# A change to a kernel

A Trainium2 kernel in raw Bass. Each change is traced through the code before it is run; then its result is given, and at the end why.

## The inputs

From the reference program:

~~~python
D_MODEL = 2048
BATCH = 1
SEQ = 256
DEPTH = 1
CHUNK = 64
EPS = 1e-6
POOL_WIDTH = 1024
POOL_WINDOWS = (2, 4, 8, 16)
N_POOL_GROUPS = 4
POOL_GROUP = POOL_WIDTH // N_POOL_GROUPS
N_Q_HEADS = 16
N_KV_HEADS = 4
HEAD_DIM = 64
ATTN_WIDTH = N_Q_HEADS * HEAD_DIM
KV_WIDTH = N_KV_HEADS * HEAD_DIM
WINDOW = 128
WINDOW_CHUNKS = WINDOW // CHUNK
CONV_WIDTH = 1024
CONV_KERNEL = 31
N_BRANCHES = 3
IN_SPLITS = (POOL_WIDTH, POOL_WIDTH, ATTN_WIDTH, KV_WIDTH, KV_WIDTH, ATTN_WIDTH,
             CONV_WIDTH, CONV_WIDTH, CONV_WIDTH, N_BRANCHES * D_MODEL)
IN_WIDTH = 2 * POOL_WIDTH + 2 * ATTN_WIDTH + 2 * KV_WIDTH + 3 * CONV_WIDTH + N_BRANCHES * D_MODEL
kernel_name = "hybrid_pool_swa_conformer_parallel"
_drawn_inputs = setup_inputs
def setup_inputs(seed: int = 0) -> dict:
    key = jax.random.key(seed)
    ks = jax.random.split(key, 20)
    f32 = jnp.float32
    def nrm(k, shape, scale):
        return jax.random.normal(k, shape, f32) * scale
    L, D = DEPTH, D_MODEL
    return {
        "x": nrm(ks[0], (BATCH, SEQ, D), 1.0),
        "c": nrm(ks[1], (BATCH, D), 1.0),
        "norm_g": 1.0 + nrm(ks[2], (L, D), 0.05),
        "w_ada": nrm(ks[3], (L, D, 3 * D), 0.5 * D ** -0.5),
        "b_ada": nrm(ks[4], (L, 3 * D), 0.01),
        "w_in": nrm(ks[5], (L, D, IN_WIDTH), D ** -0.5),
        "pool_w": nrm(ks[6], (L, N_POOL_GROUPS, POOL_GROUP, POOL_GROUP), POOL_GROUP ** -0.5),
        "pool_scale": 1.0 + nrm(ks[7], (L, POOL_WIDTH), 0.1),
        "attn_sink": nrm(ks[8], (L, N_Q_HEADS), 1.0),
        "conv_dw": nrm(ks[9], (L, CONV_KERNEL, CONV_WIDTH), CONV_KERNEL ** -0.5),
        "conv_dw_b": nrm(ks[10], (L, CONV_WIDTH), 0.01),
        "conv_ln_g": 1.0 + nrm(ks[11], (L, CONV_WIDTH), 0.05),
        "conv_ln_b": nrm(ks[12], (L, CONV_WIDTH), 0.01),
        "conv_pw": nrm(ks[13], (L, CONV_WIDTH, CONV_WIDTH), CONV_WIDTH ** -0.5),
        "w_branch_pool": nrm(ks[14], (L, POOL_WIDTH, D), POOL_WIDTH ** -0.5),
        "w_branch_attn": nrm(ks[15], (L, ATTN_WIDTH, D), ATTN_WIDTH ** -0.5),
        "w_branch_conv": nrm(ks[16], (L, CONV_WIDTH, D), CONV_WIDTH ** -0.5),
        "w_out": nrm(ks[17], (L, D, D), D ** -0.5),
        "final_g": 1.0 + nrm(ks[18], (D,), 0.05),
    }
def setup_inputs(seed=0):
    import zlib
    import numpy as np
    out = dict(_drawn_inputs(seed))
    spreads = {}
    factors = {'norm_g': 6.072,
     'b_ada': 8.0,
     'pool_scale': 5.814,
     'attn_sink': 8.0,
     'conv_dw_b': 64.0,
     'conv_ln_g': 49.522,
     'conv_ln_b': 200.0}
    for name, (base, spread) in spreads.items():
        noise = np.random.default_rng([zlib.crc32(name.encode()), seed]).standard_normal(out[name].shape)
        drawn = base * np.exp(spread * noise) if base else spread * noise
        out[name] = __import__('jax').numpy.asarray(drawn.astype(out[name].dtype))
    for name, factor in factors.items():
        out[name] = (out[name] * factor).astype(out[name].dtype)
    return out
~~~

## The kernel

This version passes the check below. Parts that the changes do not touch are left out, as marked.

~~~python
import concourse.bass as bass
from concourse import mybir
from contextlib import ExitStack
P = 128
D_MODEL, SEQ = 2048, 256
TH = SEQ // P
KT = D_MODEL // P
COLS = 512
PK = 4
RING = 4
EPS = 1e-6
BRANCH = 1024
BT = BRANCH // P
TAPS = 31
HEADS, KV_HEADS, HEAD_DIM = 16, 4, 64
GROUP = HEADS // KV_HEADS
CHUNK = 64
WINDOWS = (2, 4, 8, 16)
PAD = 16
SLOT = TAPS - 1 + SEQ
COL_POOL_U, COL_POOL_Z, COL_Q, COL_KV, COL_ATTN_Z = 0, 1024, 2048, 3072, 3584
COL_CONV_A, COL_CONV_B, COL_CONV_Z, COL_GATES = 4608, 5632, 6656, 7680
MASKED = -1e30
V_NORM_G, V_B_ADA, V_POOL_SCALE, V_DW_B, V_LN_G, V_LN_B, V_ROWS = 0, 16, 64, 72, 80, 88, 96
CHUNKS = [("a0", 4), ("b0", 4), ("a1", 4), ("b1", 4), ("u0", 4), ("u1", 4), ("zp0", 4), ("zp1", 4),
# ... lines 26 to 30 left out
OPEN = ("a0", "b0", "a1", "b1", "u0", "u1", "zp0")
QUARTERS = 4
WIDTH = len(OPEN)
OPENING = WIDTH * QUARTERS
STAY = 2
NUM, CHUNK_OF, END = {}, {}, {}
# ... lines 37 to 46 left out
M_END = _m
LOADS = [(_kind, 0, _i) for _kind in ("scale", "shift") for _i in range(4)]
# ... lines 49 to 53 left out
GATE_AFTER = (112, 113, 115, 116, 118, 119, 121, 122, 124, 125, 127, 128, 130, 131, 133, 134)
# ... lines 55 to 58 left out
LOAD_OF = {load: g for g, load in enumerate(LOADS)}
RAWS = 6
SLOT_OF, BEFORE = [], []
_last = {_s: -1 for _s in range(RAWS)}
for _g in range(len(LOADS)):
# ... lines 64 to 66 left out
    _last[_s] = _g
def load_of(m):
    return LOAD_OF["weights", m, 0]
def landed(g):
    return 16 * sum(s == SLOT_OF[g] for s in SLOT_OF[:g + 1])
def shifts(g):
    return sum(load[0] == "shift" for load in LOADS[:g + 1])
def raws(g):
    return g + 1 - shifts(g)
TAPS_AT = {m: 4 for m in range(26, 88)}
QUAD = 32
def program(nc, a, out):
    F32 = mybir.dt.float32
    F32R = mybir.dt.float32r
    ALU = mybir.AluOpType
    ACT = mybir.ActivationFunctionType
    AX = mybir.AxisListType.X
    SHARE = 1280
    base = 16512
    KB = 1024
    def at(name, shape, dt, offset):
        return nc.alloc_sbuf_tensor_at(name, shape, dt, offset=base + offset)
    act_h = at("act_h", [P, KT, SEQ], F32R, 0)
    act_l = at("act_l", [P, KT, SEQ], F32R, 16 * KB)
    wh = at("wh", [P, RING, PK, COLS], F32R, 32 * KB)
    wl = at("wl", [P, RING, PK, COLS], F32R, 64 * KB)
    raw = [at(f"raw{s}", [P, PK, COLS], F32, offset * KB) for s, offset in enumerate((96, 104, 112, 120, 128, 184))]
# ... lines 94 to 98 left out
    shift_rows = at("shift_rows", [P, COLS], F32, 178 * KB)
# ... lines 100 to 132 left out
    x_res = at("x_res", [P, TH, D_MODEL], F32, 128 * KB)
# ... lines 134 to 138 left out
    vec = at("vec", [P, V_ROWS], F32, 201 * KB)
# ... lines 140 to 151 left out
    mod_scale = small[:, 52:56]
# ... lines 153 to 159 left out
    out_rstd = small[:, 88:90]
# ... lines 161 to 164 left out
    with ctx:
        def bank(name, shape):
            return ctx.enter_context(nc.psum_tensor(name, shape, F32))
        def sem(name):
            return ctx.enter_context(nc.semaphore(name))
        acc = [bank("acc_even", [P, TH, COLS]), bank("acc_odd", [P, TH, COLS])]
        pa = bank("side_a", [P, 2 * COLS])
        pb = bank("side_b", [P, 2 * COLS])
# ... lines 173 to 178 left out
        stored = sem("stored")
        loaded = [sem(f"loaded_{s}") for s in range(RAWS)]
        high_done = sem("high_done")
        raw_done = sem("raw_done")
        shift_done = sem("shift_done")
        used = sem("used")
        acc_free = [sem("acc_even_free"), sem("acc_odd_free")]
        pool_chain, dve_chain = sem("pool_chain"), sem("dve_chain")
        ident_ready, consts_ready, pads_ready = sem("ident_ready"), sem("consts_ready"), sem("pads_ready")
        counts_ready = sem("counts_ready")
        vec_t, vec_ready, c_ready = sem("vec_transposed"), sem("vec_ready"), sem("c_ready")
        c_spread = sem("c_spread")
        first_loaded, first_high, first_low = sem("first_half_loaded"), sem("first_half_high"), sem("first_half_low")
        part_copied, part_added, part_done = sem("part_copied"), sem("part_added"), sem("part_done")
        part_silu = sem("part_silu")
        var_ready, root_ready = sem("var_ready"), sem("root_ready")
        x_squared, x_scaled = sem("x_squared"), sem("x_scaled")
        x_t, x_copied = sem("x_transposed"), sem("x_copied")
        shift_copied = sem("shift_copied")
        mod_t, mod_ready = sem("mod_transposed"), sem("mod_ready")
        h_full, h_high, h_ready = sem("h_full"), sem("h_high"), sem("h_ready")
# ... lines 200 to 217 left out
        out_ready, out_high = sem("out_ready"), sem("out_high_half_ready")
# ... lines 219 to 226 left out
        out_rows = out[0].rearrange("(h p) n -> p h n", p=P)
        SOURCE = {"a0": (w_in, COL_CONV_A), "a1": (w_in, COL_CONV_A + COLS), "b0": (w_in, COL_CONV_B),
# ... lines 229 to 241 left out
        def freed(name):
            return acc_free[NUM[name] % 2], NUM[name] // 2 + 1
        def sums_of(name):
            return acc[NUM[name] % 2] if name in NUM else pa_tok
        PARTS = WIDTH - STAY
        part_banks = [pa[:, 0:COLS], pa[:, COLS:2 * COLS], pb[:, COLS:2 * COLS]]
        def part_turn(m, h):
            return 2 * (PARTS * (m // WIDTH) + m % WIDTH - STAY) + h
        def scale_columns(q):
            return pb[:, 1:1 + PK] if q else pb[:, COLS:COLS + PK]
        def x_side(b):
            return acc[b % 2][:, :, :].rearrange("p h (t s) -> p (h t) s", s=SEQ)
        UNITS = 2 * KV_HEADS
        PAIRS = GROUP // 2
        def unit_pair(u):
            return u // 4
        def unit_heads(u):
            for n in range(GROUP):
                j = n // PAIRS
                yield n, j, 2 * unit_pair(u) + j, PAIRS * (u // 2 % 2) + n % PAIRS
        def score_step(u):
            return 71 + 2 * u
        @block.sync
        def _(sp):
            sp.dma_start(c_in, a["c"][0].rearrange("(p k) -> p k", k=KT)).then_inc(c_loaded, 16)
            for g, (kind, q, i) in enumerate(LOADS):
                if g == 1:
                    for h in range(TH):
                        sp.dma_start(x_tok[:, h, :], x_rows[:, h, :]).then_inc(x_loaded[h], 16)
                before = BEFORE[g]
                if before >= 0 and LOADS[before][0] == "shift":
                    sp.wait_ge(shift_done, shifts(before))
                elif before >= 0:
                    sp.wait_ge(raw_done, raws(before))
                if kind == "weights":
                    name, piece, _ = CHUNK_OF[q]
                    w, col = SOURCE[name]
                    k0 = PK * piece
                else:
                    w, k0 = w_ada, PK * i
                    col = COLS * q + {"shift": 0, "scale": D_MODEL, "gate": 2 * D_MODEL}[kind]
                first = 0
                if g == load_of(0):
                    first = PK // 2
                    sp.dma_start(raw[SLOT_OF[g]][:, 0:first, :], w[:, k0:k0 + first, col:col + COLS]
                                 ).then_inc(first_loaded, 16)
                sp.dma_start(raw[SLOT_OF[g]][:, first:PK, :], w[:, k0 + first:k0 + PK, col:col + COLS]
                             ).then_inc(loaded[SLOT_OF[g]], 16)
            for h in range(TH):
                sp.wait_ge(out_ready, h + 1)
                sp.dma_start(out_rows[:, h, 0:SHARE], x_res[:, h, 0:SHARE]).then_inc(stored, 16)
            sp.wait_ge(stored, 16 * 2 * TH)
        @block.gpsimd
        def _(pool):
            count = [0]
            def chained(ins):
                count[0] += 1
                ins.then_inc(pool_chain, 1)
                pool.wait_ge(pool_chain, count[0])
            chained(nc.gpsimd.memset(ident[:, :], 0.0))
            nc.gpsimd.affine_select(out=ident[:, :], in_=ident[:, :], compare_op=ALU.not_equal, fill=1.0,
                                    base=0, pattern=[[-1, P]], channel_multiplier=1).then_inc(ident_ready, 1)
            for row, name, rows in ((V_NORM_G, "norm_g", 16), (V_B_ADA, "b_ada", 48),
                                    (V_POOL_SCALE, "pool_scale", 8), (V_DW_B, "conv_dw_b", 8),
                                    (V_LN_G, "conv_ln_g", 8), (V_LN_B, "conv_ln_b", 8)):
                pool.dma_start(vec_rows[row:row + rows, :], a[name][0].rearrange("(r p) -> r p", p=P)
                               ).then_inc(vec_loaded, 16)
            tap_view = a["conv_dw"][0].rearrange("k (t c) -> (k t) c", c=P)
            for i in range(2):
                pool.dma_start(tap_rows[0:124, i, :], tap_view[124 * i:124 * (i + 1), :]).then_inc(tap_loaded, 16)
            pool.dma_start(sinks, a["attn_sink"][0, :].partition_broadcast(P)).then_inc(sink_loaded, 16)
            nc.gpsimd.iota(inv_count[:, 3, :], pattern=[[1, PAD]], base=1, channel_multiplier=0,
                           allow_small_or_imprecise_dtypes=True).then_inc(counts_ready, 1)
            nc.gpsimd.memset(ones[:, :], 1.0)
            chained(nc.gpsimd.memset(mask[:, :], 0.0))
            nc.gpsimd.memset(mask[0:CHUNK, CHUNK:P], MASKED)
            nc.gpsimd.memset(mask[0:CHUNK, P + 3 * CHUNK:P + 4 * CHUNK], MASKED)
            nc.gpsimd.memset(mask[CHUNK:P, P:P + CHUNK], MASKED).then_inc(consts_ready, 1)
            pool.wait_ge(h_ready, KT)
            pool.dma_start(pool_w[:, :, :, :], a["pool_w"][0].rearrange("g (k p) n -> p g k n", p=P)
                           ).then_inc(pool_w_loaded, 16)
            nc.gpsimd.memset(conv_slots[:, 2:BT + 2, 0:TAPS - 1], 0.0)
            nc.gpsimd.memset(pool_in[:, :, 0:PAD], 0.0).then_inc(pads_ready, 1)
            pool.wait_ge(used, END["pw1"])
            pool.dma_start(x_res[:, :, :], x_rows).then_inc(x_res_loaded, 16)
            pool.dma_start(final_rows[:, :], a["final_g"].partition_broadcast(P)).then_inc(final_loaded, 16)
            pool.wait_ge(y_t, 6)
            pool.dma_start(gate_rows[:, :], a["b_ada"][0, 2 * D_MODEL:3 * D_MODEL].partition_broadcast(P)
                           ).then_inc(gate_b_loaded, 16)
        @block.scalar
        def _(act):
            def split(m):
                if m < M_END:
                    g = load_of(m)
                    act.wait_ge(loaded[SLOT_OF[g]], landed(g))
                    if m >= RING:
                        act.wait_ge(used, m - RING + 1)
                    nc.scalar.activation(wh[:, m % RING], raw[SLOT_OF[g]][:, :, :], ACT.Copy).then_inc(high_done, 1)
            def evacuate(name, dst, func):
                act.wait_ge(used, END[name])
                nc.scalar.activation(dst, sums_of(name)[:, :, :], func).then_inc(acc_free[NUM[name] % 2], 1)
            def spread(dst, src, ready, count, signal):
                act.wait_ge(ready, count)
                nc.scalar.activation(dst, src, ACT.Copy).then_inc(signal, 1)
            def by_tiles(bank_):
                return bank_[:, :].rearrange("p (t s) -> p t s", t=4)
# ... lines 348 to 352 left out
                    act.wait_ge(x_squared, h)
                nc.scalar.activation(square_out[:, :], x_tok[:, h, :], ACT.Square,
                                     accum_out=x_sum[:, h:h + 1]).then_inc(x_squared, 1)
            act.wait_ge(var_ready, 1)
            nc.scalar.activation(x_rstd, x_var, ACT.Sqrt).then_inc(root_ready, 1)
            for b in range(4):
                spread(x_chan[:, 4 * b:4 * b + 4, :], x_side(b), x_t, b + 1, x_copied)
            def copy_shift(q):
                spread(shift_rows[:, :], pb[:, 0:COLS], shift_done, 4 * (q + 1), shift_copied)
            def first_split(half):
                g = load_of(0)
                tiles = slice(PK // 2 * half, PK // 2 * (half + 1))
                if half:
                    act.wait_ge(loaded[SLOT_OF[g]], landed(g))
                else:
                    act.wait_ge(first_loaded, 16)
                nc.scalar.activation(wh[:, 0, tiles, :], raw[SLOT_OF[g]][:, tiles, :], ACT.Copy
                                     ).then_inc(high_done if half else first_high, 1)
            def modulate_tile(t):
                act.wait_ge(mod_ready, 1)
                nc.scalar.activation(act_h[:, t, :], x_chan[:, t, :], ACT.Identity, scale=mod_scale[:, t:t + 1],
                                     bias=mod_shift[:, t:t + 1]).then_inc(h_high, 1)
            def modulate(q):
                act.wait_ge(mod_ready, q + 1)
                act.wait_ge(h_ready, PK * q)
                for t in range(PK):
                    last = nc.scalar.activation(h_tmp[:, t, :], x_chan[:, PK * q + t, :], ACT.Identity,
                                                scale=mod_scale[:, t:t + 1], bias=mod_shift[:, t:t + 1])
                last.then_inc(h_full, 1)
                act.wait_ge(h_full, q)
                nc.scalar.activation(act_h[:, PK * q:PK * q + PK, :], h_tmp[:, :, :], ACT.Copy).then_inc(h_high, PK)
            def keep(m):
                act.wait_ge(used, m + 1)
                for h in range(TH):
                    nc.scalar.activation(part[CHUNK_OF[m][0]][:, h, :], part_banks[part_turn(m, h) % 3], ACT.Copy
                                         ).then_inc(part_copied, 1)
            copy_shift(0)
            first_split(0)
            modulate_tile(0)
            modulate_tile(1)
            first_split(1)
            modulate_tile(2)
            modulate_tile(3)
            for k in range(QUARTERS - 1):
                m = WIDTH * k
                split(m + 1)
                split(m + 2)
                if k == 1:
                    keep(m - 1)
                split(m + 3)
# ... lines 403 to 415 left out
            def softmax_exp(u):
                width = P * (u % 2 + 1)
                act.wait_ge(max_ready, u + 1)
                for g in range(GROUP):
                    cols = slice(g * width, (g + 1) * width)
                    nc.scalar.activation(probs[:, cols], probs[:, cols], ACT.Exp, bias=neg_max[:, g:g + 1],
                                         accum_out=denom[:, g:g + 1])
                nc.scalar.activation(sink_exp, sink_exp, ACT.Exp).then_inc(exp_done, 1)
            def copy_probs(u):
                width = COLS * (u % 2 + 1)
                act.wait_ge(probs_td, u + 1)
                nc.scalar.activation(probs_t[:, :, :].rearrange("p k c -> p (k c)")[:, 0:width],
                                     pb[:, 0:width], ACT.Copy).then_inc(probs_copied, 1)
            def take_q(i):
                name = f"q{i}"
                act.wait_ge(used, END[name])
                for h in range(TH):
                    last = nc.scalar.activation(
                        q_tok[:, h, :].rearrange("p (g k d) -> p k g d", k=2, g=GROUP),
                        sums_of(name)[:, h, :].rearrange("p (k g d) -> p k g d", k=2, g=GROUP), ACT.Copy)
                last.then_inc(acc_free[NUM[name] % 2], 1)
            def gate_sigmoid(name, buffer, merges):
                if merges:
                    act.wait_ge(merged_ready, merges)
                evacuate(name, gate_sig[buffer][:, :, :], ACT.Sigmoid)
            def square_result(j, h, ready):
                act.wait_ge(res_ready, ready)
                if j or h:
                    act.wait_ge(res_squared, TH * j + h)
                nc.scalar.activation(square_dump, x_res[:, h, bass.ts(j, COLS)], ACT.Square,
                                     accum_out=out_sums[:, 4 * h + j:4 * h + j + 1]).then_inc(res_squared, 1)
            for m in range(OPENING - WIDTH - RING + 1, M_END):
# ... lines 448 to 525 left out
                if m == 100:
                    act.wait_ge(ln_silu, 1)
                    nc.scalar.activation(c_h[:, :, :], conv_acc, ACT.Copy).then_inc(ln_high, 1)
                if m in (111, 113):
                    b = (m - 111) // 2
# ... lines 531 to 536 left out
                        square_result((m - 140) // 4, h, (m - 140) // 4 + 1)
                if m == 138:
                    nc.scalar.activation(out_rstd, x_var, ACT.Sqrt)
                split(m + RING)
            for h in range(TH):
                square_result(3, h, 4 + h)
                act.wait_ge(var_ready, 3 + h)
                nc.scalar.activation(out_rstd[:, h:h + 1], out_sum[:, h:h + 1], ACT.Sqrt).then_inc(root_ready, 1)
                act.wait_ge(rstd_ready, h + 1)
                half = x_res[:, h, SHARE:D_MODEL]
                nc.scalar.activation(half, half, ACT.Copy, scale=out_rstd[:, h:h + 1]).then_inc(out_high, 1)
                act.wait_ge(out_high, h + 1)
                act.dma_start(out_rows[:, h, SHARE:D_MODEL], half).then_inc(stored, 16)
        @block.vector
        def _(dve):
            count = [0]
            def chained(ins):
                count[0] += 1
                ins.then_inc(dve_chain, 1)
                dve.wait_ge(dve_chain, count[0])
            def split(m):
                if m < M_END:
                    dve.wait_ge(high_done, m + 1)
                    nc.vector.tensor_tensor(wl[:, m % RING], raw[SLOT_OF[load_of(m)]][:, :, :],
                                            wh[:, m % RING].bitcast(F32), ALU.subtract).then_inc(raw_done, 1)
            def low_halves(number, dst_h, dst_l, src):
                dve.wait_ge(y_high, number)
                nc.vector.tensor_tensor(dst_l, src[:, :].rearrange("p (t s) -> p t s", t=4),
                                        dst_h.bitcast(F32), ALU.subtract).then_inc(y_ready, 1)
            def inverse_root(root, var, tmp, number):
                dve.wait_ge(root_ready, number)
                chained(nc.vector.reciprocal(root, root))
                chained(nc.vector.scalar_tensor_tensor(tmp, root, -0.5, root, ALU.mult, ALU.mult))
                chained(nc.vector.tensor_tensor(tmp, tmp, var, ALU.mult))
                chained(nc.vector.scalar_tensor_tensor(root, tmp, 1.5, root, ALU.add, ALU.mult))
            def vectors():
                dve.wait_ge(vec_t, 1)
                nc.vector.tensor_copy(vec[:, :], pa[:, 0:V_ROWS])
                nc.vector.tensor_copy(taps[:, :].rearrange("p (i r) -> p i r", i=2),
                                      pa[:, 128:640].rearrange("p (i r) -> p i r", i=2)[:, :, 0:124]
                                      ).then_inc(vec_ready, 1)
                dve.wait_ge(vec_ready, 1)
                scale_b = vec[:, V_B_ADA + KT:V_B_ADA + 2 * KT]
                chained(nc.vector.tensor_scalar(scale_b, scale_b, 1.0, None, ALU.add))
            def scale_piece(q, i):
                g = LOAD_OF["scale", q, i]
                if q and i == 0:
                    dve.wait_ge(mod_t, q)
                dve.wait_ge(loaded[SLOT_OF[g]], landed(g))
                if i:
                    dve.wait_ge(raw_done, raws(LOAD_OF["scale", q, i - 1]))
                for t in range(PK):
                    src, column = raw[SLOT_OF[g]][:, t, :], c_act[:, PK * i + t:PK * i + t + 1]
                    if i == 0 and t == 0:
                        last = nc.vector.tensor_scalar(ada_sums[:, :], src, column, None, ALU.mult)
                    else:
                        last = nc.vector.scalar_tensor_tensor(ada_sums[:, :], src, column, ada_sums[:, :],
                                                              ALU.mult, ALU.add)
                    if t < PK - 1:
                        chained(last)
                last.then_inc(raw_done, 1)
            def first_split_rest():
                tiles = slice(PK // 2, PK)
                dve.wait_ge(high_done, 1)
                nc.vector.tensor_tensor(wl[:, 0, tiles, :], raw[SLOT_OF[load_of(0)]][:, tiles, :],
                                        wh[:, 0, tiles, :].bitcast(F32), ALU.subtract).then_inc(raw_done, 1)
            def first_split_tile(t):
                dve.wait_ge(first_high, 1)
                nc.vector.tensor_tensor(wl[:, 0, t, :], raw[SLOT_OF[load_of(0)]][:, t, :], wh[:, 0, t, :].bitcast(F32),
                                        ALU.subtract).then_inc(first_low, 1)
            def modulation_columns(q):
                k = PK * q
                dve.wait_ge(mod_t, q + 1)
                if q:
                    dve.wait_ge(h_high, PK * q)
                chained(nc.vector.tensor_tensor(mod_scale, scale_columns(q), vec[:, V_B_ADA + KT + k:V_B_ADA + KT + k + 4],
                                                ALU.add))
                nc.vector.tensor_tensor(mod_scale, mod_scale, vec[:, V_NORM_G + k:V_NORM_G + k + 4], ALU.mult)
                groups = pb[:, 0:COLS].rearrange("p (t g r) -> p t g r", t=PK, g=PK)[:, :, :, 0]
                chained(nc.vector.tensor_reduce(mod_shift, groups, AX, ALU.add))
                nc.vector.tensor_tensor(mod_shift, mod_shift, vec[:, V_B_ADA + k:V_B_ADA + k + 4], ALU.add
                                        ).then_inc(mod_ready, 1)
            def hidden_tile(t):
                dve.wait_ge(mod_ready, 1)
                chained(nc.vector.tensor_scalar(h_tmp[:, t, :], x_chan[:, t, :], mod_scale[:, t:t + 1],
                                                mod_shift[:, t:t + 1], ALU.mult, ALU.add))
                dve.wait_ge(h_high, t + 1)
                nc.vector.tensor_tensor(act_l[:, t, :], h_tmp[:, t, :], act_h[:, t, :].bitcast(F32), ALU.subtract
                                        ).then_inc(h_ready, 1)
            def hidden_low(q):
                dve.wait_ge(h_high, PK * (q + 1))
                nc.vector.tensor_tensor(act_l[:, PK * q:PK * q + PK, :], h_tmp[:, :, :],
                                        act_h[:, PK * q:PK * q + PK, :].bitcast(F32), ALU.subtract).then_inc(h_ready, PK)
            def add_part(m):
                total = part[CHUNK_OF[m][0]]
                dve.wait_ge(used, m + 1)
                dve.wait_ge(part_copied, 2 * PARTS)
                for h in range(TH):
                    nc.vector.tensor_tensor(total[:, h, :], part_banks[part_turn(m, h) % 3], total[:, h, :], ALU.add
                                            ).then_inc(part_added, 1)
            def last_part(name):
                total = part[name][:, :, :]
                dve.wait_ge(used, END[name])
                dve.wait_ge(part_added, 4 * PARTS)
                ins = nc.vector.tensor_tensor(total, sums_of(name)[:, :, :], total, ALU.add)
                if name in NUM:
                    ins.then_inc(acc_free[NUM[name] % 2], 1)
                    dve.wait_ge(*freed(name))
                    nc.vector.engine_nop().then_inc(part_done, 1)
                else:
                    ins.then_inc(part_done, 1)
            dve.wait_ge(c_ready, 1)
            nc.vector.tensor_copy(c_wide[:, :, :], c_act.unsqueeze(2).broadcast_to([P, KT, QUAD])).then_inc(c_spread, 1)
            scale_piece(0, 0)
            dve.wait_ge(x_squared, 2)
            nc.vector.tensor_scalar(x_var, x_sum, 1.0 / D_MODEL, EPS, ALU.mult, ALU.add).then_inc(var_ready, 1)
            dve.wait_ge(var_ready, 1)
            inverse_root(x_rstd, x_var, newton, 1)
            for h in range(TH):
                last = nc.vector.tensor_scalar(x_tok[:, h, :], x_tok[:, h, :], x_rstd[:, h:h + 1], None, ALU.mult)
            last.then_inc(x_scaled, 1)
            scale_piece(0, 1)
            scale_piece(0, 2)
            scale_piece(0, 3)
            vectors()
            modulation_columns(0)
            hidden_tile(0)
            first_split_tile(0)
            hidden_tile(1)
            first_split_tile(1)
            first_split_rest()
            hidden_tile(2)
            hidden_tile(3)
            dve.wait_ge(counts_ready, 1)
            for g in range(4):
                chained(nc.vector.tensor_scalar(inv_count[:, g, :], inv_count[:, 3, :], float(WINDOWS[g]), None, ALU.min))
            chained(nc.vector.reciprocal(inv_count[:, :, :], inv_count[:, :, :]))
            for k in range(QUARTERS - 1):
                m = WIDTH * k
# ... lines 676 to 738 left out
            def pool_gated(i):
                half = zs_pool[:, :, bass.ts(i, COLS)]
                dve.wait_ge(pool_mm, i + 1)
                if i:
                    dve.wait_ge(*freed("zp1"))
                else:
                    dve.wait_ge(part_silu, 2)
                nc.vector.tensor_tensor(half, (pb_tok, pa_tok)[i], pool_silu[i][:, :, :], ALU.mult
                                        ).then_inc(pool_z_used, 1)
            def score_max(u):
# ... lines 749 to 762 left out
                nc.vector.scalar_tensor_tensor(masked, scores, HEAD_DIM ** -0.5,
                                               shown.unsqueeze(1).broadcast_to([P, GROUP, width]),
                                               ALU.mult, ALU.add).then_inc(scores_read, 1)
                dve.wait_ge(scores_read, u + 1)
                chained(nc.vector.tensor_reduce(row_max, masked, AX, ALU.max))
                chained(nc.vector.tensor_tensor(highest, highest, sink, ALU.max))
                nc.vector.tensor_tensor(sink_exp.rearrange("p (j g) -> p j g", j=2), sink, highest, ALU.subtract)
                nc.vector.tensor_scalar(neg_max, row_max, -1.0, None, ALU.mult).then_inc(max_ready, 1)
            def denominators(u):
                dve.wait_ge(exp_done, u + 1)
                chained(nc.vector.tensor_tensor(denom, denom, sink_exp, ALU.add))
                nc.vector.reciprocal(inv_den, denom).then_inc(denom_ready, 1)
            def attend(u):
                h = u % 2
                dve.wait_ge(pv_done, u + 1)
                dve.wait_ge(denom_ready, u + 1)
                dve.wait_ge(*freed(f"za{unit_pair(u)}"))
                for n, _, hkv, g in unit_heads(u):
                    z = zs_attn[:, h, bass.ts(hkv * GROUP + g, HEAD_DIM)]
                    last = nc.vector.scalar_tensor_tensor(z, pb[:, bass.ts(n, HEAD_DIM)], inv_den[:, n:n + 1], z,
                                                          ALU.mult, ALU.mult)
                last.then_inc(attn_ready, 1)
            def merge(branch, j):
# ... lines 786 to 795 left out
                else:
                    nc.vector.tensor_tensor(gates, sums_of(name)[:, :, :], gates, ALU.mult
                                            ).then_inc(acc_free[NUM[name] % 2], 1)
                    dve.wait_ge(*freed(name))
                    nc.vector.tensor_tensor(total, total, gates, ALU.add).then_inc(merged_ready, 1)
            def gate_piece(q, i):
                g = LOAD_OF["gate", q, i]
                dve.wait_ge(loaded[SLOT_OF[g]], landed(g))
                if q and i == 0:
                    dve.wait_ge(gate_rows_mm, q)
                for t in range(PK):
# ... lines 807 to 809 left out
                    else:
# ... lines 811 to 814 left out
                        last = nc.vector.scalar_tensor_tensor(gate_sums[:, :], src, column, gate_sums[:, :],
                                                              ALU.mult, ALU.add)
                    last.then_inc(gate_summed if t < PK - 1 else raw_done, 1)
            def residual(j):
                name, cols = f"o{j}", bass.ts(j, COLS)
                dve.wait_ge(used, END[name])
                if j:
                    dve.wait_ge(res_ready, j)
                nc.vector.tensor_tensor(out_tmp[:, :, :], sums_of(name)[:, :, :],
                                        gate_rows[:, cols].unsqueeze(1).broadcast_to([P, TH, COLS]), ALU.mult
                                        ).then_inc(acc_free[NUM[name] % 2], 1)
                dve.wait_ge(*freed(name))
                nc.vector.tensor_tensor(x_res[:, :, cols], x_res[:, :, cols], out_tmp[:, :, :], ALU.add
                                        ).then_inc(res_ready, 1)
            def scale_result(j):
                cols = bass.ts(j, COLS)
                if j == 0:
                    dve.wait_ge(final_loaded, 16)
                dve.wait_ge(res_squared, TH * (j + 1))
                nc.vector.tensor_tensor(x_res[:, :, cols], x_res[:, :, cols],
                                        final_rows[:, cols].unsqueeze(1).broadcast_to([P, TH, COLS]), ALU.mult)
            taps_done = 0
            for m in range(OPENING - WIDTH - RING + 1, M_END):
# ... lines 838 to 882 left out
                if m == 98:
                    dve.wait_ge(ln_sq_summed, 1)
                    nc.vector.tensor_scalar(ln_stat[:, :], pa[:, COLS:COLS + SEQ], 1.0 / BRANCH, EPS,
                                            ALU.mult, ALU.add).then_inc(var_ready, 1)
                    dve.wait_ge(var_ready, 2)
                    inverse_root(ln_rstd[:, :], ln_stat[:, :], ln_newton[:, :], 2)
# ... lines 889 to 905 left out
                if m in (116, 122, 128, 134):
# ... lines 907 to 909 left out
                    row = gate_rows[:, bass.ts(q, COLS)]
                    nc.vector.tensor_tensor(row, row, pa[:, 0:COLS], ALU.add).then_inc(gate_added, 1)
                if m in (131, 133, 135, 137):
                    j = (m - 131) // 2
# ... lines 914 to 938 left out
            for h in range(TH):
                rest = x_res[:, h, cols]
                dve.wait_ge(tile_summed, h + 1)
                chained(nc.vector.tensor_tensor(out_tmp[:, h, :], sums_of("o3")[:, h, :], gate_rows[:, cols],
                                                ALU.mult))
                nc.vector.tensor_tensor(rest, rest, out_tmp[:, h, :], ALU.add).then_inc(res_ready, 1)
                dve.wait_ge(res_squared, 3 * TH + h + 1)
                total = out_sum[:, h:h + 1]
                chained(nc.vector.tensor_reduce(total, out_sums[:, 4 * h:4 * h + 4], AX, ALU.add))
                nc.vector.tensor_scalar(total, total, 1.0 / D_MODEL, EPS, ALU.mult, ALU.add).then_inc(var_ready, 1)
                chained(nc.vector.tensor_tensor(rest, rest, final_rows[:, cols], ALU.mult))
                dve.wait_ge(var_ready, 3 + h)
                inverse_root(out_rstd[:, h:h + 1], total, newton[:, h:h + 1], 3 + h)
                nc.vector.engine_nop().then_inc(rstd_ready, 1)
                half = x_res[:, h, 0:SHARE]
                nc.vector.tensor_scalar(half, half, out_rstd[:, h:h + 1], None, ALU.mult).then_inc(out_ready, 1)
        @block.tensor
        def _(pe):
            def products(lhs_h, lhs_l, k, slot, i, sums, h, begin, end):
                tokens = slice(P * h, P * (h + 1))
                xh, xl = lhs_h[:, k, tokens], lhs_l[:, k, tokens]
                nc.tensor.matmul(sums, xh, wh[:, slot, i, :], start=begin, stop=False)
                nc.tensor.matmul(sums, xh, wl[:, slot, i, :], start=False, stop=False)
                return nc.tensor.matmul(sums, xl, wh[:, slot, i, :], start=False, stop=end)
            def piece(lhs_h, lhs_l, k0, m, sums, first, last):
                pe.wait_ge(raw_done, raws(load_of(m)))
                for i in range(PK):
                    for h in range(TH):
                        ins = products(lhs_h, lhs_l, k0 + i, m % RING, i, sums[:, h, :], h,
                                       first and i == 0, last and i == PK - 1)
                ins.then_inc(used, 1)
            def first_piece(sums):
                for i in range(PK):
                    pe.wait_ge(h_ready, i + 1)
                    if i < PK // 2:
                        pe.wait_ge(first_low, i + 1)
                    if i == PK // 2:
                        pe.wait_ge(raw_done, raws(load_of(0)))
                    for h in range(TH):
                        ins = products(act_h, act_l, i, 0, i, sums[:, h, :], h, i == 0, False)
                ins.then_inc(used, 1)
            def transpose4(dst, src, ready):
                for t in range(4):
                    for h in range(TH):
                        ins = nc.tensor.transpose(dst[:, SEQ * t + P * h:SEQ * t + P * (h + 1)],
                                                  src(h, t), ident[:, :])
                ins.then_inc(ready, 1)
            def block_of(buf, col=0):
                return lambda h, t: buf[:, h, col + P * t:col + P * (t + 1)]
            def shift_piece(q, i):
                g = LOAD_OF["shift", q, i]
                pe.wait_ge(loaded[SLOT_OF[g]], landed(g))
                if q and i == 0:
                    pe.wait_ge(mod_ready, q)
                for t in range(PK):
                    rows = slice(QUAD * t, QUAD * (t + 1))
                    ins = nc.tensor.matmul(pb[rows, 0:COLS], c_wide[:, PK * i + t, :], raw[SLOT_OF[g]][:, t, :],
                                           start=(i == 0), stop=(i == 3), tile_position=(0, QUAD * t))
                ins.then_inc(shift_done, 1)
            def scale_sums(q):
                pe.wait_ge(raw_done, raws(LOAD_OF["scale", q, 3]))
                pe.wait_ge(consts_ready, 1)
                for t in range(PK):
                    ins = nc.tensor.matmul(scale_columns(q)[:, t:t + 1], ada_sums[:, P * t:P * (t + 1)], ones[:, 0:1],
                                           start=True, stop=True)
                return ins
            def modulation(q):
                pe.wait_ge(shift_copied, q + 1)
                for t in range(PK):
                    ins = nc.tensor.transpose(pb[:, P * t:P * (t + 1)], shift_rows[:, P * t:P * (t + 1)], ident[:, :])
                if q:
                    ins = scale_sums(q)
                ins.then_inc(mod_t, 1)
            def halves(m):
                pe.wait_ge(raw_done, raws(load_of(m)))
                for h in range(TH):
                    turn = part_turn(m, h)
                    if 3 <= turn < 3 + 2 * PARTS:
                        pe.wait_ge(part_copied, turn - 2)
                    elif turn >= 3:
                        pe.wait_ge(part_added, turn - 2 - 2 * PARTS)
                    for i in range(PK):
                        ins = products(act_h, act_l, PK * (m // WIDTH) + i, m % RING, i, part_banks[turn % 3], h,
                                       i == 0, i == PK - 1)
                ins.then_inc(used, 1)
            def x_transposes(b):
                if b >= 2:
                    pe.wait_ge(x_copied, b - 1)
                dst = x_side(b)
                for t in range(4):
                    for h in range(TH):
                        ins = nc.tensor.transpose(dst[:, t, P * h:P * (h + 1)],
                                                  x_tok[:, h, COLS * b + P * t:COLS * b + P * (t + 1)], ident[:, :])
                ins.then_inc(x_t, 1)
            pe.wait_ge(ident_ready, 1)
            pe.wait_ge(x_scaled, 1)
            pe.wait_ge(c_spread, 1)
            x_transposes(0)
            x_transposes(1)
            shift_piece(0, 0)
            x_transposes(2)
            shift_piece(0, 1)
            x_transposes(3)
            pe.wait_ge(vec_loaded, 16 * 6)
            pe.wait_ge(tap_loaded, 16 * 2)
            nc.tensor.transpose(pa[:, 0:V_ROWS], vec_rows[0:V_ROWS, :], ident[0:V_ROWS, 0:V_ROWS])
            nc.tensor.transpose(pa[:, 128:252], tap_rows[0:124, 0, :], ident[0:124, 0:124])
            nc.tensor.transpose(pa[:, 384:508], tap_rows[0:124, 1, :], ident[0:124, 0:124]).then_inc(vec_t, 1)
            shift_piece(0, 2)
            scale_sums(0)
            shift_piece(0, 3)
            modulation(0)
            pe.wait_ge(x_copied, 4)
            pe.wait_ge(vec_ready, 1)
            for k in range(QUARTERS - 1):
                if k:
                    pe.wait_ge(h_ready, PK * (k + 1))
                for j in range(WIDTH):
                    m = WIDTH * k + j
                    if m == 0:
                        first_piece(sums_of(OPEN[0]))
# ... lines 1060 to 1065 left out
                    if j == 5:
                        modulation(k + 1)
            pe.wait_ge(h_ready, KT)
            def pool_mix(i):
                pe.wait_ge(mixed_ready, i + 1)
# ... lines 1071 to 1082 left out
            def unit_scores(u):
                h = u % 2
                width = P * (h + 1)
                if u:
                    pe.wait_ge(scores_read, u)
                pe.wait_ge(q_copied, 1 + min(u, 1))
                pe.wait_ge(k_copied, 1)
                for n, j, hkv, g in sorted(unit_heads(u), key=lambda head: (head[3], head[1])):
                    rows = slice(HEAD_DIM * j, HEAD_DIM * (j + 1))
                    ins = nc.tensor.matmul(pa[:, SEQ * n:SEQ * n + width], q_chan[rows, unit_pair(u), g, P * h:P * (h + 1)],
                                           k_chan[rows, unit_pair(u), 0:width], start=True, stop=True)
                ins.then_inc(scores_done, 1)
            def unit_transpose(u):
                h = u % 2
                width = P * (h + 1)
                pe.wait_ge(exp_done, u + 1)
                if u:
                    pe.wait_ge(attn_ready, u)
                for kt in range(h + 1):
                    for g in range(GROUP):
                        ins = nc.tensor.transpose(pb[:, COLS * kt + P * g:COLS * kt + P * (g + 1)],
                                                  probs[:, g * width + P * kt:g * width + P * (kt + 1)], ident[:, :])
                ins.then_inc(probs_td, 1)
            def unit_values(u):
                h = u % 2
                pe.wait_ge(probs_copied, u + 1)
                for n, _, hkv, _ in unit_heads(u):
                    for kt in range(h + 1):
                        ins = nc.tensor.matmul(pb[:, HEAD_DIM * n:HEAD_DIM * (n + 1)],
                                               probs_t[:, kt, P * n:P * (n + 1)],
                                               kv_tok[:, kt, SEQ + HEAD_DIM * hkv:SEQ + HEAD_DIM * (hkv + 1)],
                                               start=(kt == 0), stop=(kt == h))
                ins.then_inc(pv_done, 1)
            def column_sums(dst, ready):
                nc.tensor.matmul(dst, ones[:, :], ln_stat[:, :], start=True, stop=True).then_inc(ready, 1)
# ... lines 1118 to 1225 left out
            for h in range(TH):
                for r in range(RING):
                    m = M_END - RING + r
                    if h == 0:
                        pe.wait_ge(raw_done, raws(load_of(m)))
                    for i in range(PK):
                        ins = products(act_h, act_l, PK * r + i, m % RING, i, sums_of("o3")[:, h, :], h,
                                       r == 0 and i == 0, r == RING - 1 and i == PK - 1)
                ins.then_inc(tile_summed, 1)
_INPUTS = ["x", "c", "norm_g", "w_ada", "b_ada", "w_in", "pool_w", "pool_scale", "attn_sink", "conv_dw",
           "conv_dw_b", "conv_ln_g", "conv_ln_b", "conv_pw", "w_branch_pool", "w_branch_attn",
           "w_branch_conv", "w_out", "final_g"]
def kernel(**inputs):
# ... lines 1239 to 1243 left out
    for name in _INPUTS:
        array = np.ascontiguousarray(inputs[name])
        arrays[f"in_{name}"] = array
        args[name] = nc.dram_tensor(f"in_{name}", array.shape, mybir.dt.from_np(array.dtype),
                                    kind="ExternalInput").ap()
    out = nc.dram_tensor("out", (1, SEQ, D_MODEL), mybir.dt.float32, kind="ExternalOutput").ap()
# ... lines 1250 to 1253 left out
~~~

## The check

Each version is built for the chip and then run in the instruction-level simulator with its race detector on. The run must end, and the outputs must be finite and agree with the reference within bounds. A version can fail by a data race, a semaphore race, a deadlock, NaN or inf, wrong values, a read of memory that it has not written, or a refusal by the build. The simulator fills memory that was never written with NaN and refuses most reads of bytes that still belong to an earlier tile. The race detector takes semaphore waits and drains, with what follows from them, as order. Queue order serves between TensorE's matmuls and transposes, except in the row-tile case below; on another engine it does not order a compute instruction's write after an earlier compute instruction's read, whatever the distance. It also counts as data races, when nothing orders them, two engines on one PSUM bank and 32-partition quadrant, reads included; two matmuls from different row tiles of one tiling mode into one bank and quadrant; and two Pool instructions in which different Q7 cores both read or both write the same 16 partitions, the cores being counted from each operand's start partition. A wait on an engine's compute instruction covers its earlier compute instructions. Most reads of SBUF or PSUM bytes last written under another tensor's name are refused, padding included.

## Change 1, to the kernel above

~~~diff
--- before.py
+++ after.py
@@ -187,7 +187,7 @@
         ident_ready, consts_ready, pads_ready = sem("ident_ready"), sem("consts_ready"), sem("pads_ready")
         counts_ready = sem("counts_ready")
         vec_t, vec_ready, c_ready = sem("vec_transposed"), sem("vec_ready"), sem("c_ready")
-        c_spread = sem("c_spread")
+        c_spread, first_scale_t, first_shift_copied = sem("c_spread"), sem("first_scale_transposed"), sem("first_shift_copied")
         first_loaded, first_high, first_low = sem("first_half_loaded"), sem("first_half_high"), sem("first_half_low")
         part_copied, part_added, part_done = sem("part_copied"), sem("part_added"), sem("part_done")
         part_silu = sem("part_silu")
@@ -288,9 +288,11 @@
                 sp.dma_start(raw[SLOT_OF[g]][:, first:PK, :], w[:, k0 + first:k0 + PK, col:col + COLS]
                              ).then_inc(loaded[SLOT_OF[g]], 16)
             for h in range(TH):
-                sp.wait_ge(out_ready, h + 1)
-                sp.dma_start(out_rows[:, h, 0:SHARE], x_res[:, h, 0:SHARE]).then_inc(stored, 16)
-            sp.wait_ge(stored, 16 * 2 * TH)
+                for n in range(2):
+                    cols = slice(SHARE // 2 * n, SHARE // 2 * (n + 1))
+                    sp.wait_ge(out_ready, 2 * h + n + 1)
+                    sp.dma_start(out_rows[:, h, cols], x_res[:, h, cols]).then_inc(stored, 16)
+            sp.wait_ge(stored, 16 * 4 * TH)
         @block.gpsimd
         def _(pool):
             count = [0]
@@ -359,15 +361,14 @@
                 spread(x_chan[:, 4 * b:4 * b + 4, :], x_side(b), x_t, b + 1, x_copied)
             def copy_shift(q):
                 spread(shift_rows[:, :], pb[:, 0:COLS], shift_done, 4 * (q + 1), shift_copied)
-            def first_split(half):
+            def first_split_tile(t):
+                act.wait_ge(first_loaded, 16)
+                nc.scalar.activation(wh[:, 0, t, :], raw[SLOT_OF[load_of(0)]][:, t, :], ACT.Copy).then_inc(first_high, 1)
+            def first_split_rest():
                 g = load_of(0)
-                tiles = slice(PK // 2 * half, PK // 2 * (half + 1))
-                if half:
-                    act.wait_ge(loaded[SLOT_OF[g]], landed(g))
-                else:
-                    act.wait_ge(first_loaded, 16)
-                nc.scalar.activation(wh[:, 0, tiles, :], raw[SLOT_OF[g]][:, tiles, :], ACT.Copy
-                                     ).then_inc(high_done if half else first_high, 1)
+                tiles = slice(PK // 2, PK)
+                act.wait_ge(loaded[SLOT_OF[g]], landed(g))
+                nc.scalar.activation(wh[:, 0, tiles, :], raw[SLOT_OF[g]][:, tiles, :], ACT.Copy).then_inc(high_done, 1)
             def modulate_tile(t):
                 act.wait_ge(mod_ready, 1)
                 nc.scalar.activation(act_h[:, t, :], x_chan[:, t, :], ACT.Identity, scale=mod_scale[:, t:t + 1],
@@ -386,11 +387,13 @@
                 for h in range(TH):
                     nc.scalar.activation(part[CHUNK_OF[m][0]][:, h, :], part_banks[part_turn(m, h) % 3], ACT.Copy
                                          ).then_inc(part_copied, 1)
-            copy_shift(0)
-            first_split(0)
+            act.wait_ge(shift_done, 4)
+            nc.scalar.activation(shift_rows[:, 0:SEQ], pb[:, 0:SEQ], ACT.Copy).then_inc(shift_copied, 1)
+            first_split_tile(0)
+            first_split_tile(1)
             modulate_tile(0)
             modulate_tile(1)
-            first_split(1)
+            first_split_rest()
             modulate_tile(2)
             modulate_tile(3)
             for k in range(QUARTERS - 1):
@@ -543,10 +546,11 @@
                 act.wait_ge(var_ready, 3 + h)
                 nc.scalar.activation(out_rstd[:, h:h + 1], out_sum[:, h:h + 1], ACT.Sqrt).then_inc(root_ready, 1)
                 act.wait_ge(rstd_ready, h + 1)
-                half = x_res[:, h, SHARE:D_MODEL]
-                nc.scalar.activation(half, half, ACT.Copy, scale=out_rstd[:, h:h + 1]).then_inc(out_high, 1)
-                act.wait_ge(out_high, h + 1)
-                act.dma_start(out_rows[:, h, SHARE:D_MODEL], half).then_inc(stored, 16)
+                for n, (lo, hi) in enumerate(((SHARE, SHARE + 448), (SHARE + 448, D_MODEL))):
+                    some = x_res[:, h, lo:hi]
+                    nc.scalar.activation(some, some, ACT.Copy, scale=out_rstd[:, h:h + 1]).then_inc(out_high, 1)
+                    act.wait_ge(out_high, 2 * h + n + 1)
+                    act.dma_start(out_rows[:, h, lo:hi], some).then_inc(stored, 16)
         @block.vector
         def _(dve):
             count = [0]
@@ -601,7 +605,7 @@
                 nc.vector.tensor_tensor(wl[:, 0, tiles, :], raw[SLOT_OF[load_of(0)]][:, tiles, :],
                                         wh[:, 0, tiles, :].bitcast(F32), ALU.subtract).then_inc(raw_done, 1)
             def first_split_tile(t):
-                dve.wait_ge(first_high, 1)
+                dve.wait_ge(first_high, t + 1)
                 nc.vector.tensor_tensor(wl[:, 0, t, :], raw[SLOT_OF[load_of(0)]][:, t, :], wh[:, 0, t, :].bitcast(F32),
                                         ALU.subtract).then_inc(first_low, 1)
             def modulation_columns(q):
@@ -609,13 +613,16 @@
                 dve.wait_ge(mod_t, q + 1)
                 if q:
                     dve.wait_ge(h_high, PK * q)
-                chained(nc.vector.tensor_tensor(mod_scale, scale_columns(q), vec[:, V_B_ADA + KT + k:V_B_ADA + KT + k + 4],
-                                                ALU.add))
-                nc.vector.tensor_tensor(mod_scale, mod_scale, vec[:, V_NORM_G + k:V_NORM_G + k + 4], ALU.mult)
+                    scale_part(q)
                 groups = pb[:, 0:COLS].rearrange("p (t g r) -> p t g r", t=PK, g=PK)[:, :, :, 0]
                 chained(nc.vector.tensor_reduce(mod_shift, groups, AX, ALU.add))
                 nc.vector.tensor_tensor(mod_shift, mod_shift, vec[:, V_B_ADA + k:V_B_ADA + k + 4], ALU.add
                                         ).then_inc(mod_ready, 1)
+            def scale_part(q):
+                k = PK * q
+                chained(nc.vector.tensor_tensor(mod_scale, scale_columns(q), vec[:, V_B_ADA + KT + k:V_B_ADA + KT + k + 4],
+                                                ALU.add))
+                nc.vector.tensor_tensor(mod_scale, mod_scale, vec[:, V_NORM_G + k:V_NORM_G + k + 4], ALU.mult)
             def hidden_tile(t):
                 dve.wait_ge(mod_ready, 1)
                 chained(nc.vector.tensor_scalar(h_tmp[:, t, :], x_chan[:, t, :], mod_scale[:, t:t + 1],
@@ -659,11 +666,15 @@
             scale_piece(0, 2)
             scale_piece(0, 3)
             vectors()
+            dve.wait_ge(first_scale_t, 1)
+            scale_part(0)
+            dve.wait_ge(shift_done, 4)
+            nc.vector.tensor_copy(shift_rows[:, SEQ:COLS], pb[:, SEQ:COLS]).then_inc(first_shift_copied, 1)
+            first_split_tile(0)
             modulation_columns(0)
             hidden_tile(0)
-            first_split_tile(0)
+            first_split_tile(1)
             hidden_tile(1)
-            first_split_tile(1)
             first_split_rest()
             hidden_tile(2)
             hidden_tile(3)
@@ -950,8 +961,9 @@
                 dve.wait_ge(var_ready, 3 + h)
                 inverse_root(out_rstd[:, h:h + 1], total, newton[:, h:h + 1], 3 + h)
                 nc.vector.engine_nop().then_inc(rstd_ready, 1)
-                half = x_res[:, h, 0:SHARE]
-                nc.vector.tensor_scalar(half, half, out_rstd[:, h:h + 1], None, ALU.mult).then_inc(out_ready, 1)
+                for lo in (0, SHARE // 2):
+                    some = x_res[:, h, lo:lo + SHARE // 2]
+                    nc.vector.tensor_scalar(some, some, out_rstd[:, h:h + 1], None, ALU.mult).then_inc(out_ready, 1)
         @block.tensor
         def _(pe):
             def products(lhs_h, lhs_l, k, slot, i, sums, h, begin, end):
@@ -1045,8 +1057,9 @@
             nc.tensor.transpose(pa[:, 128:252], tap_rows[0:124, 0, :], ident[0:124, 0:124])
             nc.tensor.transpose(pa[:, 384:508], tap_rows[0:124, 1, :], ident[0:124, 0:124]).then_inc(vec_t, 1)
             shift_piece(0, 2)
-            scale_sums(0)
+            scale_sums(0).then_inc(first_scale_t, 1)
             shift_piece(0, 3)
+            pe.wait_ge(first_shift_copied, 1)
             modulation(0)
             pe.wait_ge(x_copied, 4)
             pe.wait_ge(vec_ready, 1)
~~~

### Trace

1. The diff, hunk by hunk.
   - Semaphores: adds `first_scale_t` and `first_shift_copied`.
   - SP tail: two stores per token half, on `out_ready` 1..4; `stored` target 128.
   - ACT first split: tiles 0 and 1 of `wh` slot 0 separately, `first_high` now reaching 2; the rest increments `high_done`.
   - ACT opening: `copy_shift(0)` becomes a copy of `pb[:, 0:SEQ]` to `shift_rows[:, 0:SEQ]`.
   - ACT tail: columns 1280:1728 and 1728:2048, `out_high` 1..4.
   - DVE: `first_split_tile` waits `t + 1`; `scale_part` is taken out of `modulation_columns`.
   - DVE opening: early `scale_part(0)`, then a copy of `pb[:, SEQ:COLS]` to `shift_rows[:, SEQ:COLS]`; splits reordered.
   - DVE tail: two scalings of 640 columns.
   - PE: `scale_sums(0)` increments `first_scale_t`; a wait on `first_shift_copied` precedes `modulation(0)`.

2. Output stores. For h=0, DVE writes columns 0:640 and 640:1280, each with `out_ready` +1; SP waits 1, then 2. For h=1 it waits 3 and 4. ACT's waits are `2 * h + n + 1` = 1, 2, 3, 4, each after its own increment. DMAs: 2·2 from SP and 2·2 from ACT, eight in all, 8·16 = 128 = `16 * 4 * TH`. The final SP wait is for the full total, so interleaved partial increments cannot satisfy it early. The column ranges join at 640, 1280 and 1728 and end at 2048. This closes.

3. First weight split. ACT waits `first_loaded` 16, writes `wh[:, 0, 0]` (`first_high` 1), then `wh[:, 0, 1]` (2). DVE's `first_split_tile(0)` waits 1 and `first_split_tile(1)` waits 2, so each subtraction follows its own copy. `first_low` becomes 1 and 2 in tile order, as `pe.wait_ge(first_low, i + 1)` expects. The rest runs from `loaded` through `high_done` 1 to `raw_done`; a wait on that `raw_done` also covers the earlier DVE reads of the raw slot. This closes.

4. Does the new DVE order close a wait cycle? DVE `first_split_tile(0)` now precedes `modulation_columns(0)`. It needs ACT's copy, which needs `shift_done` 4 (through the preceding ACT instruction) and `first_loaded`. PE reaches `shift_done` 4 without `mod_ready`: `shift_piece(0, i)` skips that wait for q=0, and `scale_sums(0)` needs only `raw_done` from DVE's `scale_piece(0, 3)`, issued earlier, and `consts_ready`. DVE's `hidden_tile(0)` then needs `h_high` 1 from ACT's `modulate_tile(0)`, which needs `mod_ready` 1, issued by DVE just before. No cycle appears in the printed lines. The part of `LOADS` after the eight opening entries is left out, so the exact place of weight load 0 is not verified here.

5. `scale_part(0)`. PE writes `scale_columns(0)` = `pb[:, 512:516]`, the second bank of `pb`, and the last matmul carries `first_scale_t`. DVE waits for it before reading. Meanwhile `shift_piece(0, 3)` writes `pb[rows, 0:COLS]`, the first bank. Different banks, so no conflict there. The last write to `mod_scale` comes before the instruction that increments `mod_ready`, and a wait on an engine's compute instruction covers its earlier compute instructions, so ACT's scale read is ordered. `vec` is ready from `vectors()`, whose last operation is chained. This closes.

6. `shift_rows` and PE. The two copies write disjoint columns 0:256 and 256:512 of the tensor. PE waits `first_shift_copied` 1, then `shift_copied` 1 inside `modulation(0)`, before its transposes read `shift_rows` and overwrite `pb[:, 0:512]`. The read-before-write order of both readers against PE is therefore given. The later full copy, `copy_shift(1)`, waits `shift_done` 8, which PE reaches after those transposes. This closes for PE.

7. The two readers of `pb` against each other. ACT runs:
   `act.wait_ge(shift_done, 4)`
   `nc.scalar.activation(shift_rows[:, 0:SEQ], pb[:, 0:SEQ], ACT.Copy).then_inc(shift_copied, 1)`
   and DVE runs:
   `dve.wait_ge(shift_done, 4)`
   `nc.vector.tensor_copy(shift_rows[:, SEQ:COLS], pb[:, SEQ:COLS]).then_inc(first_shift_copied, 1)`
   Which bank does each touch? `pa` and `pb` have 1024 fp32 per partition, 4 KiB, which is two banks of 2 KiB. Columns 0:256 are bytes 0:1024 and columns 256:512 are bytes 1024:2048. Both lie in the first bank of `pb`, on all four quadrants.

8. Does anything order these two reads? ACT's `shift_copied` is waited on only by PE; `first_shift_copied` is waited on only by PE. DVE's waits before its copy are `first_scale_t` 1, which PE raises before `shift_piece(0, 3)`, and `shift_done` 4, which comes from `shift_piece(0, 3)` itself. Neither depends on ACT's copy. ACT's earlier waits before its copy, `var_ready`, `x_t` and `shift_done` among them: none depends on DVE's copy. DVE's next wait on ACT is `first_high` 1 in `first_split_tile(0)`, after the copy, so it orders nothing before it. The two reads are therefore unordered in both directions, and both become ready on the same increment of `shift_done`.

9. Is a read against a read in disjoint columns harmful? The Trainium skill's PSUM page states that ScalarE and VectorE reading the same bank and quadrant at once raise `PSUM_COLLISION`, disjoint columns included, and that the colliding readers mostly get wrong data. The check counts two engines on one bank and 32-partition quadrant as a data race, reads included. The split by columns does not separate them. In the version before, ACT alone read all of `pb[:, 0:COLS]` at this point.

10. Remaining places, briefly. `part_banks` and `scale_columns(1)` use `pb` later, behind `mod_ready` or `h_ready` chains that follow both copies. The DVE copy is fp32 PSUM to SBUF, a legal operand pair, with one PSUM input. `scale_part` likewise has a single PSUM input. No further fault is found.

11. Weighing. Stores, splits, scale columns and the PE waits are all ordered. The ACT and DVE copies out of the first `pb` bank are ordered by nothing on any schedule, and they occur in the opening, before any output. The forecast is a data race reported as a PSUM bank conflict between ScalarE and VectorE at these two copies.

Verdict before the run: it fails with a data race (chance of passing: 4 in 100).

### Result

The version failed with a data race.

~~~text
PsumBankConflict: PSUM bank conflict (core 0): Activation READ(side_b) and the earlier DVE READ(side_b) both use PSUM bank 6, partitions 0-31, and nothing orders them: the earlier instruction is DVE instruction #30 and engine Activation is only synchronized with DVE instructions through #24.
Prior Instruction I-1372 : DVE TensorCopy wait:S[shift_done]>=4 out=[dt.float32@shift_rows_64_set+256:[[512, 128], [1, 256]]] in=[dt.float32@side_b_set+256:[[1024, 128], [1, 256]]]  update:S[first_shift_copied]++1
Current Instruction I-576 : ACT Activation wait:S[shift_done]>=4 out=[dt.float32@shift_rows_64_set:[[512, 128], [1, 256]]] in=[dt.float32@side_b_set:[[1024, 128], [1, 256]], 0, 1, 0] func=ActivationFunctionType.Copy  update:S[shift_copied]++1
~~~

## Trying a fix

Steps 7 to 9 found it: `side_b` is `pb`, bank 6 its first bank; I-1372 is the DVE copy (instruction #30), I-576 the Activation copy, and Activation knows DVE only through #24. A repair must separate quadrants; splitting partitions does that without another wait.

~~~diff
--- before.py
+++ after.py
@@ -389,5 +389,5 @@
                                          ).then_inc(part_copied, 1)
             act.wait_ge(shift_done, 4)
-            nc.scalar.activation(shift_rows[:, 0:SEQ], pb[:, 0:SEQ], ACT.Copy).then_inc(shift_copied, 1)
+            nc.scalar.activation(shift_rows[0:P // 2, :], pb[0:P // 2, 0:COLS], ACT.Copy).then_inc(shift_copied, 1)
             first_split_tile(0)
             first_split_tile(1)
@@ -670,5 +670,5 @@
             scale_part(0)
             dve.wait_ge(shift_done, 4)
-            nc.vector.tensor_copy(shift_rows[:, SEQ:COLS], pb[:, SEQ:COLS]).then_inc(first_shift_copied, 1)
+            nc.vector.tensor_copy(shift_rows[P // 2:P, :], pb[P // 2:P, 0:COLS]).then_inc(first_shift_copied, 1)
             first_split_tile(0)
             modulation_columns(0)
~~~

ACT then reads partitions 0:64 and DVE 64:128 of the bank, so they share no quadrant. Together they still fill all 128 rows and 512 columns of `shift_rows`, and PE waits for both before its transposes. No count and no allocation changes. The remaining risk is a second fault behind this early stop, in the reordered splits or the tail stores, or in the left-out part of `LOADS`; the printed waits show none. Chance of passing: 88 in 100.

The patched version passed the check.

The run confirms that the partition split meets the check, with both copies still started by `shift_done` 4 and no wait between them; the patched version was not run on a chip. It cures the fault: the two reads may still overlap, but in different quadrants, and no order is added. It gives up the split by columns. Separate quadrants were not the only repair, as the try has it: a wait that orders the two reads, or one engine alone copying the bank, would also meet the rule. The other hunks passed together with it, so none is proven alone.

## Why change 1 failed

The deciding rule, from the check's text and the PSUM page of the Trainium skill alike, is that two engines on one bank and 32-partition quadrant with nothing to order them conflict, reads included; disjoint columns do not help. Before the change, `copy_shift(0)` on ACT was the only reader of these sums at this point. A chip can be harmed too when the reads overlap in time: that page measured such collisions on trn2, with an error and mostly wrong data for the readers.

The trace in hindsight. Steps 7 and 8 decided it, and their conclusions hold: one 2 KiB bank for both halves, and no wait between the two copies in either direction. Step 8's list of DVE's earlier waits is not complete: DVE also waits, among others, for `x_squared` 2 and `root_ready` 1, but ACT raises both before its copy, so they do not order the two reads. Recounted, the store total of 8·16 = 128 and the `out_high` counts of 1 to 4 hold. Step 4 left the place of weight load 0 in `LOADS` open, as those lines are left out; the patched version ran to its end with the same order of splits, so no deadlock arises there. It also keeps the store and `scale_part(0)` hunks, so its pass settles that those parts meet the check.

To carry over. When a copy out of PSUM is split between ScalarE and VectorE by columns, work out the 2 KiB bank of each half; if both halves share a bank and quadrant, look for a wait that orders the two reads, or split by whole quadrants instead. The same question arises for any two engines on one bank and quadrant, writes included.
